# A change to a kernel

A Trainium2 kernel in Tile for eight cores. Each change is traced through the code before it is run; then its result is given, and at the end why.

## The inputs

From the reference program:

~~~python
D_MODEL = 2048
BATCH = 1
SEQ = 1024
DEPTH = 1
CHUNK = 64
Q_BLOCK = 128
N_MIXERS = 4
BRANCH = D_MODEL
EPS = 1e-6
NEG_INF = -1e30
DIFF_V_DIM = 256
DIFF_HEADS = BRANCH // DIFF_V_DIM
DIFF_QK_DIM = DIFF_V_DIM // 2
BAND_HEAD_DIM = 64
BAND_HEADS = BRANCH // BAND_HEAD_DIM
BAND_PAST_CHUNKS = 8
BAND_PAST = BAND_PAST_CHUNKS * CHUNK
BAND_LEN = BAND_PAST + CHUNK
REL_CLIP = 256
FOX_HEAD_DIM = 128
FOX_HEADS = BRANCH // FOX_HEAD_DIM
POOL_WINDOWS = (2, 4, 8, 16)
POOL_GROUP = BRANCH // len(POOL_WINDOWS)
kernel_name = "hybrid_interleaved_streaming_encoder"
_drawn_inputs = setup_float32
def setup_float32(seed: int = 0) -> dict:
    key = jax.random.key(0)
    ks = jax.random.split(key, 24)
    f32 = jnp.float32
    def nrm(k, shape, scale):
        return jax.random.normal(k, shape, f32) * scale
    D, W = D_MODEL, BRANCH
    return {
        "x": nrm(ks[0], (BATCH, SEQ, D), 1.0),
        "c": nrm(ks[1], (BATCH, D), 1.0),
        "ada_w": nrm(ks[2], (DEPTH, D, 3 * D), 0.5 * D ** -0.5),
        "ada_b": nrm(ks[3], (DEPTH, 3 * D), 0.02),
        "norm_pre": 1.0 + nrm(ks[4], (DEPTH, D), 0.05),
        "norm_post": 1.0 + nrm(ks[5], (DEPTH, D), 0.05),
        "diff_w_in": nrm(ks[6], (D, 4 * W), D ** -0.5),
        "diff_w_out": nrm(ks[7], (W, D), W ** -0.5),
        "diff_lambda_q1": nrm(ks[8], (DIFF_QK_DIM,), 0.1),
        "diff_lambda_k1": nrm(ks[9], (DIFF_QK_DIM,), 0.1),
        "diff_lambda_q2": nrm(ks[10], (DIFF_QK_DIM,), 0.1),
        "diff_lambda_k2": nrm(ks[11], (DIFF_QK_DIM,), 0.1),
        "diff_subln": 1.0 + nrm(ks[12], (DIFF_V_DIM,), 0.05),
        "band_w_in": nrm(ks[13], (D, 4 * W), D ** -0.5),
        "band_w_out": nrm(ks[14], (W, D), W ** -0.5),
        "band_rel_bias": nrm(ks[15], (BAND_HEADS, 2 * REL_CLIP + 1), 0.5),
        "fox_w_in": nrm(ks[16], (D, 4 * W + FOX_HEADS), D ** -0.5),
        "fox_w_out": nrm(ks[17], (W, D), W ** -0.5),
        "fox_forget_bias": 2.0 + nrm(ks[18], (FOX_HEADS,), 0.5),
        "pool_w_in": nrm(ks[19], (D, 2 * W), D ** -0.5),
        "pool_w_out": nrm(ks[20], (W, D), W ** -0.5),
        "pool_group_w": nrm(ks[21], (len(POOL_WINDOWS), POOL_GROUP, POOL_GROUP), POOL_GROUP ** -0.5),
        "pool_scale": 1.0 + nrm(ks[22], (W,), 0.1),
    }
def setup_float32(seed=0):
    import zlib
    import numpy as np
    out = dict(_drawn_inputs(seed))
    spreads = {}
    factors = {'norm_pre': 3.249,
     'norm_post': 3.669,
     'diff_lambda_q1': 6.293,
     'diff_lambda_k1': 8.0,
     'diff_lambda_q2': 6.444,
     'diff_lambda_k2': 5.28,
     'diff_subln': 4.149}
    for name, (base, spread) in spreads.items():
        noise = np.random.default_rng([zlib.crc32(name.encode()), seed]).standard_normal(out[name].shape)
        drawn = base * np.exp(spread * noise) if base else spread * noise
        out[name] = __import__('jax').numpy.asarray(drawn.astype(out[name].dtype))
    for name, factor in factors.items():
        out[name] = (out[name] * factor).astype(out[name].dtype)
    return out
def setup_inputs():
    return {k: jnp.asarray(v).astype(jnp.bfloat16) for k, v in setup_float32(0).items()}
~~~

## The kernel

This version passes the check below.

~~~python
from contextlib import ExitStack
import concourse.bass as bass
from concourse import mybir
ALL = [list(range(8))]
ACT = mybir.ActivationFunctionType
ALU = mybir.AluOpType
AX = mybir.AxisListType
BF = mybir.dt.bfloat16
F32 = mybir.dt.float32
D = 2048
S = 1024
KT = 16
EPS = 1e-6
LAMBDA_INIT = 0.8 - 0.6
QK_SCALE = 128 ** -0.5
def input_shard_spec():
    return {}
def kernel(tc, ins, outs):
    nc = tc.nc
    out = outs[0]
    x = ins["x"][0]
    ada_w = ins["ada_w"][0]
    ada_b = ins["ada_b"]
    w_in = ins["diff_w_in"]
    w_out = ins["diff_w_out"]
    with ExitStack() as ctx:
        const = ctx.enter_context(tc.sbuf_pool(name="const", bufs=1))
        big = ctx.enter_context(tc.sbuf_pool(name="big", bufs=1))
        wk = ctx.enter_context(tc.sbuf_pool(name="wk", bufs=2))
        st = ctx.enter_context(tc.sbuf_pool(name="st", bufs=4))
        early_ctx = ExitStack()
        early = early_ctx.enter_context(tc.sbuf_pool(name="early", bufs=1))
        ps_acc = ctx.enter_context(tc.psum_pool(name="ps_acc", bufs=2))
        ps_s = ctx.enter_context(tc.psum_pool(name="ps_s", bufs=2))
        ps_o = ctx.enter_context(tc.psum_pool(name="ps_o", bufs=2))
        def acc(shape, dt, name):
            return ps_acc.tile(shape, dt, name=name, tag="acc")
        def spb(shape, dt, name):
            return ps_s.tile(shape, dt, name=name, tag="sp")
        def ob(shape, dt, name):
            return ps_o.tile(shape, dt, name=name, tag="o")
        pid = nc.sync.partition_id()
        c0 = nc.sync.snap(pid * 256)
        r16 = nc.sync.snap(pid * 16)
        identf = const.tile([128, 128], F32, name="identf")
        nc.gpsimd.memset(identf[:], 0.0)
        nc.gpsimd.affine_select(
            out=identf[:], in_=identf[:], pattern=[[-1, 128]], compare_op=ALU.not_equal,
            fill=1.0, base=0, channel_multiplier=1)
        ident = const.tile([128, 128], BF, name="ident")
        nc.vector.tensor_copy(ident[:], identf[:])
        quad = const.tile([128, 128], F32, name="quad")
        nc.gpsimd.memset(quad[:], 0.0)
        for b in range(-96, 97, 32):
            nc.gpsimd.affine_select(
                out=quad[:], in_=quad[:], pattern=[[-1, 128]], compare_op=ALU.not_equal,
                fill=1.0, base=b, channel_multiplier=1)
        half = const.tile([128, 1], F32, name="half")
        nc.vector.memset(half[:], -0.5)
        mq = const.tile([1, 128], BF, name="mq")
        nc.vector.memset(mq[:], 0.0)
        nc.vector.memset(mq[:, 0:64], 1.0)
        mk = const.tile([1, 64], BF, name="mk")
        nc.vector.memset(mk[:], -1e30)
        ones = const.tile([1, 32], BF, name="ones")
        nc.vector.memset(ones[:], 1.0)
        cg = const.tile([32, 128], BF, name="cg")
        nc.sync.dma_start(out=cg[0:16, :], in_=ins["c"][0].rearrange("(a b) -> a b", b=128))
        nc.sync.dma_start(out=cg[16:32, :], in_=ins["norm_pre"][0].rearrange("(a b) -> a b", b=128))
        lqk = early.tile([128, 4, 128], BF, name="lqk")
        for i, nme in enumerate(("q1", "k1", "q2", "k2")):
            nc.scalar.dma_start(out=lqk[:, i, :],
                                in_=ins["diff_lambda_" + nme][:].unsqueeze(0).to_broadcast([128, 128]))
        gsub = const.tile([128, 256], BF, name="gsub")
        nc.scalar.dma_start(out=gsub[:], in_=ins["diff_subln"][:].unsqueeze(0).to_broadcast([128, 256]))
        xown = early.tile([128, D], BF, name="xown")
        nc.sync.dma_start(out=xown[:], in_=x.rearrange("(t r) c -> t r c", t=8)[:, bass.ds(r16, 16), :])
        ada = early.tile([128, KT, 2, 256], BF, name="ada")
        adag = early.tile([128, KT, 256], BF, name="adag")
        w_sb = big.tile([128, KT, 4, 256], BF, name="w_sb", tag="w_sb")
        aw = ada_w.rearrange("(kt p) n -> p kt n", p=128)
        ww = w_in.rearrange("(kt p) n -> p kt n", p=128)
        for k in range(0, KT, 4):
            for g in range(2):
                nc.sync.dma_start(out=ada[:, k:k + 4, g, :],
                                  in_=aw[:, k:k + 4, bass.ds(c0 + g * D, 256)])
        brow = const.tile([1, 3, 256], BF, name="brow")
        nc.sync.dma_start(out=brow[:], in_=ada_b.rearrange("o (g c) -> o g c", g=3)[:, :, bass.ds(c0, 256)])
        def load_w(g, fence):
            if fence is not None:
                nc.vector.tensor_copy(w_sb[0:1, 0, g, 0:1], fence)
            nc.sync.dma_start(out=w_sb[:, :, g, :], in_=ww[:, :, bass.ds(c0 + g * D, 256)])
        load_w(2, None)
        cgp = ob([128, 32], BF, "cgp")
        nc.tensor.transpose(cgp[:], cg[:], ident[0:32, 0:32])
        cgs = const.tile([128, 32], F32, name="cgs")
        nc.vector.tensor_copy(cgs[:], cgp[:])
        th = const.tile([128, KT], F32, name="th")
        nc.scalar.activation(th[:], cgs[:, 0:16], ACT.Tanh, scale=0.5)
        cact = const.tile([128, KT], BF, name="cact")
        nc.vector.tensor_scalar(th[:], th[:], 0.5, 0.5, ALU.mult, ALU.add)
        nc.vector.tensor_tensor(cact[:], th[:], cgs[:, 0:16], ALU.mult)
        hT = big.tile([128, 64, 16, KT], BF, name="hT")
        orecv = [big.tile([32, 8, 256], BF, name=f"orecv{b}") for b in range(4)]
        mall = const.tile([8, 512], BF, name="mall")
        gall = const.tile([1, 8, 256], BF, name="gall")
        HP = [(0, 1), (1, 2), (2, 4), (4, 8)]
        cc1 = ExitStack()
        cc = cc1.enter_context(tc.collective(
            replica_groups=ALL, shared_outs=[hT[:], mall[:], gall[:]] + [o[:] for o in orecv[0:3]],
            sems=2 + len(HP) + 3))
        sem_mod, sem_gate = cc.sems[0:2]
        sem_h = cc.sems[2:2 + len(HP)]
        sem_o = list(cc.sems[2 + len(HP):])
        mp = acc([1, 512], F32, "mp")
        for k in range(KT):
            nc.tensor.matmul(mp[:], lhsT=cact[:, k:k + 1], rhs=ada[:, k, :, :],
                             start=(k == 0), stop=(k == KT - 1))
        mrow = const.tile([1, 512], BF, name="mrow")
        nc.vector.tensor_tensor(mrow[:], mp[:], brow[:, 0:2, :].rearrange("p a b -> p (a b)"), ALU.add)
        n = cc.remote_dma_broadcast_einops(mall[:], mrow[:], remote_sem=sem_mod, repeat="R p c -> S (R p) c")
        cc.wait_inc(sem_mod, n, acquire=[mall[:]])
        ss = st.tile([128, 1], F32, name="ss")
        junk = early.tile([128, D], BF, name="junk")
        nc.scalar.activation(junk[:], xown[:], ACT.Square, scale=D ** -0.5, accum_out=ss[:])
        nc.vector.tensor_scalar(ss[:], ss[:], EPS, None, ALU.add)
        rs = st.tile([128, 1], F32, name="rs")
        nc.gpsimd.tensor_tensor(rs[:], ss[:], half[:], ALU.pow)
        xnf = early.tile([128, D], F32, name="xnf")
        nc.vector.tensor_scalar(xnf[:], xown[:], rs[:], None, ALU.mult)
        xp = []
        for q in range(2):
            tp = spb([128, 8, 128], F32, "tp")
            for kk in range(8):
                k = q * 8 + kk
                nc.tensor.transpose(tp[:, kk, :], xnf[:, k * 128:(k + 1) * 128], identf[:])
            xp.append(tp)
        modp = ob([128, 4, 8], BF, "modp")
        for j in range(4):
            nc.tensor.transpose(modp[:, j, :], mall[:, j * 128:(j + 1) * 128], ident[0:8, 0:8])
        acol = const.tile([128, 8, 2], F32, name="acol")
        bcol = const.tile([128, 8, 2], F32, name="bcol")
        nc.vector.tensor_copy(bcol[:], modp[:, 0:2, :].rearrange("p j r -> p r j"))
        nc.vector.tensor_scalar(acol[:], modp[:, 2:4, :].rearrange("p j r -> p r j"), 1.0, None, ALU.add)
        nc.vector.tensor_tensor(acol[:], acol[:], cgs[:, 16:32].rearrange("p (r j) -> p r j", j=2), ALU.mult)
        acol2 = acol[:].rearrange("p r j -> p (r j)")
        bcol2 = bcol[:].rearrange("p r j -> p (r j)")
        def send_h(i, ho):
            ta, tb = HP[i]
            tot = 0
            for t in range(ta, tb):
                tot += cc.remote_dma_broadcast_einops(
                    hT[:, t * 8:(t + 1) * 8].rearrange("p r j k -> p r (j k)"),
                    ho[:, t - ta].rearrange("p j k -> p (j k)"),
                    remote_sem=sem_h[i], repeat="R p c -> S p R c")
            cc.wait_inc(sem_h[i], tot, acquire=[hT[:, ta * 8:tb * 8]])
        def cols(c):
            return c.unsqueeze(1).to_broadcast([128, 32, c.shape[1]])
        hown01 = early.tile([128, 2, 16, KT], BF, name="hown01")
        hown23 = early.tile([128, 2, 16, KT], BF, name="hown23")
        hown47 = early.tile([128, 4, 16, KT], BF, name="hown47")
        for n01, ho in enumerate((hown01, hown23)):
            hm = early.tile([128, 32, KT], F32, name=f"hm{n01}")
            for q in range(2):
                nc.vector.tensor_tensor(
                    hm[:, :, q * 8:(q + 1) * 8],
                    xp[q][:, :, n01 * 32:(n01 + 1) * 32].rearrange("p k j -> p j k"),
                    cols(acol2[:, q * 8:(q + 1) * 8]), ALU.mult)
            nc.vector.tensor_tensor(ho[:].rearrange("p t j k -> p (t j) k"), hm[:], cols(bcol2), ALU.add)
            if n01 == 0:
                send_h(0, ho[:, 0:1])
                send_h(1, ho[:, 1:2])
        load_w(3, hown23[0:1, 0, 0, 0:1])
        send_h(2, hown23)
        for k in range(KT):
            src = xp[k // 8][:, k % 8, 64:128].rearrange("p (t j) -> p t j", j=16)
            nc.scalar.activation(hown47[:, :, :, k], src, ACT.Identity,
                                 scale=acol2[:, k:k + 1], bias=bcol2[:, k:k + 1])
            if k == 11:
                load_w(1, hown47[0:1, 0, 0, 0:1])
                load_w(0, hown47[0:1, 0, 0, 0:1])
        send_h(3, hown47)
        nc.sync.dma_start(out=adag[:], in_=aw[:, :, bass.ds(c0 + 2 * D, 256)])
        gpost = const.tile([128, 512], BF, name="gpost")
        for g in range(4):
            nc.sync.dma_start(out=gpost[g * 32:(g + 1) * 32, :],
                              in_=ins["norm_post"][:, g * 512:(g + 1) * 512].to_broadcast([32, 512]))
        xres = big.tile([128, 4, 512], BF, name="xres")
        for t in range(8):
            for g in range(4):
                p0 = g * 32 + (t % 2) * 16
                nc.sync.dma_start(
                    out=xres[p0:p0 + 16, t // 2, :],
                    in_=x[bass.ds(r16 + t * 128, 16), g * 512:(g + 1) * 512])
        lprod = early.tile([128, 2, 128], F32, name="lprod")
        lqk4 = lqk[:].rearrange("p (a b) c -> p a b c", b=2)
        nc.vector.tensor_tensor(lprod[:], lqk4[:, :, 0, :], lqk4[:, :, 1, :], ALU.mult)
        ls = const.tile([128, 2], F32, name="ls")
        nc.vector.reduce_sum(ls[:], lprod[:], axis=AX.X)
        le = const.tile([128, 2], F32, name="le")
        nc.scalar.activation(le[:], ls[:], ACT.Exp)
        neglam = const.tile([128, 1], F32, name="neglam")
        nc.vector.tensor_tensor(neglam[:], le[:, 1:2], le[:, 0:1], ALU.subtract)
        nc.vector.tensor_scalar(neglam[:], neglam[:], -LAMBDA_INIT, None, ALU.add)
        gs = const.tile([128, 256], BF, name="gs")
        nc.vector.tensor_scalar(gs[:], gsub[:], 0.5 * (1.0 - LAMBDA_INIT), None, ALU.mult)
        qkT = big.tile([128, 4, S], BF, name="qkT")
        v_sb = big.tile([128, 8, 256], BF, name="v_sb")
        zg = big.tile([128, 8, 256], BF, name="zg")
        def evac_v(t, p):
            nc.vector.tensor_copy(v_sb[:, t, :], p)
        def evac_z(t, p):
            tz = wk.tile([128, 256], F32, name="tz")
            nc.scalar.activation(tz[:], p, ACT.Tanh, scale=0.5)
            sz = wk.tile([128, 256], BF, name="sz")
            nc.vector.scalar_tensor_tensor(sz[:], tz[:], 1.0, p, ALU.add, ALU.mult)
            nc.gpsimd.tensor_tensor(zg[:, t, :], sz[:], gs[:], ALU.mult)
        def proj(t, ga, gb):
            p = acc([128, (gb - ga) * 256], F32, "pvz")
            for k in range(KT):
                nc.tensor.matmul(p[:], lhsT=hT[:, t * 8:(t + 1) * 8, :, k], rhs=w_sb[:, k, ga:gb, :],
                                 start=(k == 0), stop=(k == KT - 1))
            return p
        def proj_vz(t):
            p = proj(t, 2, 4)
            evac_v(t, p[:, 0:256])
            evac_z(t, p[:, 256:512])
        def proj_qk(b):
            for m in (0, 2, 1, 3):
                p = acc([128, 512], F32, "pqk")
                g, mm = divmod(m, 2)
                for k in range(KT):
                    nc.tensor.matmul(p[:], lhsT=w_sb[:, k, g, mm * 128:(mm + 1) * 128],
                                     rhs=hT[:, b * 32:(b + 1) * 32, :, k],
                                     start=(k == 0), stop=(k == KT - 1))
                nc.scalar.activation(qkT[:, m, b * 512:(b + 1) * 512], p[:], ACT.Copy,
                                     scale=QK_SCALE if g == 0 else 1.0)
        def scores(i):
            nk = (i + 1) * 128
            sums = st.tile([128, 2], F32, name="sums")
            mx = st.tile([128, 2], F32, name="mx")
            P = []
            for m in range(2):
                sp = spb([128, 1024], F32, "sp")
                for c in range(0, nk, 512):
                    w = min(512, nk - c)
                    last = c + w == nk
                    nc.tensor.matmul(sp[:, c:c + w], lhsT=qkT[:, m, i * 128:(i + 1) * 128],
                                     rhs=qkT[:, 2 + m, c:c + w], start=True, stop=not last)
                    if last:
                        nc.tensor.matmul(sp[:, nk - 64:nk], lhsT=mq[:], rhs=mk[:], start=False, stop=True)
                nc.vector.tensor_reduce(mx[:, m:m + 1], sp[:, 0:nk], axis=AX.X, op=ALU.max, negate=True)
                pm = wk.tile([128, S], BF, name=f"pm{m}")
                nc.scalar.activation(pm[:, 0:nk], sp[:, 0:nk], ACT.Exp, bias=mx[:, m:m + 1],
                                     accum_out=sums[:, m:m + 1])
                P.append(pm)
            return P, sums
        def attend(i, cc, P, sums):
            nk = (i + 1) * 128
            tot = st.tile([128, 2], F32, name="tot")
            nc.vector.reciprocal(tot[:], sums[:])
            nl = st.tile([128, 1], F32, name="nl")
            nc.vector.tensor_tensor(nl[:], tot[:, 1:2], neglam[:], ALU.mult)
            nc.vector.tensor_scalar(P[1][:, 0:nk], P[1][:, 0:nk], nl[:], None, ALU.mult)
            at = P[0]
            nc.vector.scalar_tensor_tensor(at[:, 0:nk], P[0][:, 0:nk], tot[:, 0:1], P[1][:, 0:nk],
                                           ALU.mult, ALU.add)
            atp = ob([128, S], BF, "atp")
            for kb in range(i + 1):
                nc.tensor.transpose(atp[:, kb * 128:(kb + 1) * 128], at[:, kb * 128:(kb + 1) * 128], ident[:])
            aT = wk.tile([128, S], BF, name="aT")
            nc.scalar.copy(aT[:, 0:nk], atp[:, 0:nk])
            op = ob([128, 256], F32, "op")
            for kb in range(i + 1):
                nc.tensor.matmul(op[:], lhsT=aT[:, kb * 128:(kb + 1) * 128], rhs=v_sb[:, kb, :],
                                 start=(kb == 0), stop=(kb == i))
            oss = st.tile([128, 1], F32, name="oss")
            junk2 = wk.tile([128, 256], BF, name="junk2", tag="jk")
            nc.scalar.activation(junk2[:], op[:], ACT.Square, scale=1.0 / 16, accum_out=oss[:])
            nc.vector.tensor_scalar(oss[:], oss[:], EPS, None, ALU.add)
            ors = st.tile([128, 1], F32, name="ors")
            nc.gpsimd.tensor_tensor(ors[:], oss[:], half[:], ALU.pow)
            og = wk.tile([128, 256], BF, name="og", bufs=4)
            nc.vector.scalar_tensor_tensor(og[:], op[:], ors[:], zg[:, i, :], ALU.mult, ALU.mult)
            b, t = divmod(i, 2)
            n = cc.remote_dma_broadcast_einops(orecv[b][t * 16:(t + 1) * 16, :, :], og[:], remote_sem=sem_o[b],
                                               rearrange="R (S j) c -> S j R c")
            if t == 1:
                cc.wait_inc(sem_o[b], 2 * n, acquire=[orecv[b][:]])
        G = const.tile([128, 512], BF, name="G")
        def gate():
            gp = acc([1, 256], F32, "gp")
            for k in range(KT):
                nc.tensor.matmul(gp[:], lhsT=cact[:, k:k + 1], rhs=adag[:, k, :],
                                 start=(k == 0), stop=(k == KT - 1))
            grow = const.tile([1, 256], BF, name="grow")
            nc.vector.tensor_tensor(grow[:], gp[:], brow[:, 2, :], ALU.add)
            n = cc.remote_dma_broadcast_einops(gall[:], grow[:], remote_sem=sem_gate, repeat="R p c -> S p R c")
            cc.wait_inc(sem_gate, n, acquire=[gall[:]])
        def gate2():
            gflat = gall[:].rearrange("p r c -> p (r c)")
            gb = acc([128, 512], F32, "gb")
            for g in range(4):
                nc.tensor.matmul(gb[g * 32:(g + 1) * 32, :], lhsT=ones[:],
                                 rhs=gflat[:, g * 512:(g + 1) * 512], start=True, stop=True,
                                 tile_position=(0, g * 32))
            nc.vector.tensor_tensor(G[:], gb[:], gpost[:], ALU.mult)
        def out_proj(b):
            orows = orecv[b][:].rearrange("p r c -> p (r c)")
            if b % 2 == 0:
                op = acc([128, KT, 32], BF, "orp")
                yp = acc([128, 512], F32, "yp")
            else:
                both = spb([128, 1024], F32, "both")
                yp = both[:, 0:512]
                op = both[:, 512:768].bitcast(BF).rearrange("p (k j) -> p k j", j=32)
            for k in range(KT):
                nc.tensor.transpose(op[:, k, :], orows[:, k * 128:(k + 1) * 128], ident[0:32, 0:32])
            oT = wk.tile([128, KT, 32], BF, name="oT")
            nc.vector.tensor_copy(oT[:], op[:])
            for k in range(KT):
                for g in range(4):
                    nc.tensor.matmul(yp[g * 32:(g + 1) * 32, :], lhsT=oT[:, k, :],
                                     rhs=wo[k // 4][:, k % 4, g * 512:(g + 1) * 512],
                                     start=(k == 0), stop=(k == KT - 1), tile_position=(0, g * 32))
            junk3 = wk.tile([128, 512], BF, name="junk3", tag="jk")
            yss = st.tile([128, 1], F32, name="yss")
            nc.scalar.activation(junk3[:], yp, ACT.Square, scale=D ** -0.5, accum_out=yss[:])
            yg = wk.tile([128, 512], F32, name="yg")
            nc.vector.tensor_tensor(yg[:], yp, G[:], ALU.mult)
            ssp = ob([128, 1], F32, "ssp")
            nc.tensor.matmul(ssp[:], lhsT=quad[:], rhs=yss[:], start=True, stop=True)
            yv = st.tile([128, 1], F32, name="yv")
            nc.vector.tensor_scalar(yv[:], ssp[:], EPS, None, ALU.add)
            yrs = st.tile([128, 1], F32, name="yrs")
            nc.gpsimd.tensor_tensor(yrs[:], yv[:], half[:], ALU.pow)
            fin = wk.tile([128, 512], BF, name="fin")
            nc.vector.scalar_tensor_tensor(fin[:], yg[:], yrs[:], xres[:, b, :], ALU.mult, ALU.add)
            n = cc.remote_dma_broadcast_einops(every[:, b], fin[:], remote_sem=sem_f[b],
                                               repeat="R p c -> S p R c")
            cc.wait_inc(sem_f[b], n, acquire=[every[:, b]])
            for g in range(4):
                for t in range(2):
                    r0 = b * 256 + t * 128
                    p0 = g * 32 + t * 16
                    nc.sync.dma_start(
                        out=out[0, r0:r0 + 128, g * 512:(g + 1) * 512].rearrange("(r j) c -> j r c", j=16),
                        in_=every[p0:p0 + 16, b, :, :])
        for g, ev in ((2, evac_v), (3, evac_z)):
            for t in range(2):
                ev(t, proj(t, g, g + 1)[:])
        proj_vz(2)
        proj_vz(3)
        proj_qk(0)
        gate()
        early_ctx.close()
        late = ctx.enter_context(tc.sbuf_pool(name="late", bufs=1, reuse_waits="tile"))
        wov = w_out.rearrange("(kt p) n -> p kt n", p=128)
        wo = []
        for k in range(0, KT, 4):
            wot = late.tile([128, 4, D], BF, name=f"wo{k}")
            nc.sync.dma_start(out=wot[:], in_=wov[:, k:k + 4, :])
            wo.append(wot)
        for i in range(4):
            attend(i, cc, *scores(i))
        proj_qk(1)
        gate2()
        proj_vz(4)
        s4 = scores(4)
        proj_vz(5)
        attend(4, cc, *s4)
        s5 = scores(5)
        proj_vz(6)
        attend(5, cc, *s5)
        s6 = scores(6)
        proj_vz(7)
        cc1.close()
        every = big.tile([128, 4, 8, 512], BF, name="every", tag="w_sb")
        with tc.collective(replica_groups=ALL, shared_outs=[orecv[3][:], every[:]], sems=5) as cc:
            sem_o.append(cc.sems[0])
            sem_f = cc.sems[1:5]
            attend(6, cc, *s6)
            attend(7, cc, *scores(7))
            for b in range(4):
                out_proj(b)
~~~

## The check

Each version is built for the chip and then run in the instruction-level simulator with its race detector on. The run must end, and the outputs must be finite and agree with the reference within bounds. A version can fail by a data race, a semaphore race, a deadlock, NaN or inf, wrong values, a read of memory that it has not written, or a refusal by the build. The simulator fills memory that was never written with NaN and refuses most reads of bytes that still belong to an earlier tile. Tile gives a tile its slot at its first write; tiles of one tag take their slots in the order in which the code first writes them, while other ready work may be reordered; a deadlock over slots is found when the kernel is built.

## Change 1, to the kernel above

~~~diff
--- before.py
+++ after.py
@@ -1,6 +1,7 @@
 from contextlib import ExitStack
 import concourse.bass as bass
 from concourse import mybir
+from concourse.libnrt import PhysicalAddress, get_dma_mask_from_physical, logical_to_physical_core_id
 ALL = [list(range(8))]
 ACT = mybir.ActivationFunctionType
 ALU = mybir.AluOpType
@@ -67,14 +68,10 @@
         cg = const.tile([32, 128], BF, name="cg")
         nc.sync.dma_start(out=cg[0:16, :], in_=ins["c"][0].rearrange("(a b) -> a b", b=128))
         nc.sync.dma_start(out=cg[16:32, :], in_=ins["norm_pre"][0].rearrange("(a b) -> a b", b=128))
-        lqk = early.tile([128, 4, 128], BF, name="lqk")
-        for i, nme in enumerate(("q1", "k1", "q2", "k2")):
-            nc.scalar.dma_start(out=lqk[:, i, :],
-                                in_=ins["diff_lambda_" + nme][:].unsqueeze(0).to_broadcast([128, 128]))
-        gsub = const.tile([128, 256], BF, name="gsub")
-        nc.scalar.dma_start(out=gsub[:], in_=ins["diff_subln"][:].unsqueeze(0).to_broadcast([128, 256]))
         xown = early.tile([128, D], BF, name="xown")
         nc.sync.dma_start(out=xown[:], in_=x.rearrange("(t r) c -> t r c", t=8)[:, bass.ds(r16, 16), :])
+        brow = const.tile([1, 3, 256], BF, name="brow")
+        nc.sync.dma_start(out=brow[:], in_=ada_b.rearrange("o (g c) -> o g c", g=3)[:, :, bass.ds(c0, 256)])
         ada = early.tile([128, KT, 2, 256], BF, name="ada")
         adag = early.tile([128, KT, 256], BF, name="adag")
         w_sb = big.tile([128, KT, 4, 256], BF, name="w_sb", tag="w_sb")
@@ -84,13 +81,17 @@
             for g in range(2):
                 nc.sync.dma_start(out=ada[:, k:k + 4, g, :],
                                   in_=aw[:, k:k + 4, bass.ds(c0 + g * D, 256)])
-        brow = const.tile([1, 3, 256], BF, name="brow")
-        nc.sync.dma_start(out=brow[:], in_=ada_b.rearrange("o (g c) -> o g c", g=3)[:, :, bass.ds(c0, 256)])
-        def load_w(g, fence):
+        def load_w(g, k0, k1, fence):
             if fence is not None:
-                nc.vector.tensor_copy(w_sb[0:1, 0, g, 0:1], fence)
-            nc.sync.dma_start(out=w_sb[:, :, g, :], in_=ww[:, :, bass.ds(c0 + g * D, 256)])
-        load_w(2, None)
+                nc.vector.tensor_copy(w_sb[0:1, k0, g, 0:1], fence)
+            nc.sync.dma_start(out=w_sb[:, k0:k1, g, :], in_=ww[:, k0:k1, bass.ds(c0 + g * D, 256)])
+        load_w(2, 0, KT, None)
+        load_w(3, 0, 8, None)
+        wz = const.tile([128, 512], BF, name="wz")
+        nc.vector.memset(wz[:], 0.0)
+        warm = spb([128, 512], F32, "warm")
+        for _ in range(13):
+            nc.tensor.matmul(warm[:], lhsT=wz[:, 0:128], rhs=wz[:], start=True, stop=True)
         cgp = ob([128, 32], BF, "cgp")
         nc.tensor.transpose(cgp[:], cg[:], ident[0:32, 0:32])
         cgs = const.tile([128, 32], F32, name="cgs")
@@ -113,11 +114,13 @@
         sem_h = cc.sems[2:2 + len(HP)]
         sem_o = list(cc.sems[2 + len(HP):])
         mp = acc([1, 512], F32, "mp")
+        nc.tensor.matmul(mp[:], lhsT=ones[:, 0:1], rhs=brow[:, 0:2, :], start=True, stop=False)
         for k in range(KT):
             nc.tensor.matmul(mp[:], lhsT=cact[:, k:k + 1], rhs=ada[:, k, :, :],
-                             start=(k == 0), stop=(k == KT - 1))
+                             start=False, stop=(k == KT - 1))
         mrow = const.tile([1, 512], BF, name="mrow")
-        nc.vector.tensor_tensor(mrow[:], mp[:], brow[:, 0:2, :].rearrange("p a b -> p (a b)"), ALU.add)
+        nc.vector.tensor_copy(mrow[:, 0:256], mp[:, 0:256])
+        nc.scalar.copy(mrow[:, 256:512], mp[:, 256:512])
         n = cc.remote_dma_broadcast_einops(mall[:], mrow[:], remote_sem=sem_mod, repeat="R p c -> S (R p) c")
         cc.wait_inc(sem_mod, n, acquire=[mall[:]])
         ss = st.tile([128, 1], F32, name="ss")
@@ -154,44 +157,48 @@
                     ho[:, t - ta].rearrange("p j k -> p (j k)"),
                     remote_sem=sem_h[i], repeat="R p c -> S p R c")
             cc.wait_inc(sem_h[i], tot, acquire=[hT[:, ta * 8:tb * 8]])
-        def cols(c):
-            return c.unsqueeze(1).to_broadcast([128, 32, c.shape[1]])
-        hown01 = early.tile([128, 2, 16, KT], BF, name="hown01")
-        hown23 = early.tile([128, 2, 16, KT], BF, name="hown23")
-        hown47 = early.tile([128, 4, 16, KT], BF, name="hown47")
-        for n01, ho in enumerate((hown01, hown23)):
-            hm = early.tile([128, 32, KT], F32, name=f"hm{n01}")
+        def cols(c, n):
+            return c.unsqueeze(1).to_broadcast([128, n, c.shape[1]])
+        hown = []
+        for i, (ta, tb) in enumerate(HP[0:3]):
+            n = (tb - ta) * 16
+            ho = early.tile([128, tb - ta, 16, KT], BF, name=f"hown{i}")
+            hm = early.tile([128, n, KT], F32, name=f"hm{i}")
             for q in range(2):
                 nc.vector.tensor_tensor(
                     hm[:, :, q * 8:(q + 1) * 8],
-                    xp[q][:, :, n01 * 32:(n01 + 1) * 32].rearrange("p k j -> p j k"),
-                    cols(acol2[:, q * 8:(q + 1) * 8]), ALU.mult)
-            nc.vector.tensor_tensor(ho[:].rearrange("p t j k -> p (t j) k"), hm[:], cols(bcol2), ALU.add)
-            if n01 == 0:
-                send_h(0, ho[:, 0:1])
-                send_h(1, ho[:, 1:2])
-        load_w(3, hown23[0:1, 0, 0, 0:1])
-        send_h(2, hown23)
+                    xp[q][:, :, ta * 16:tb * 16].rearrange("p k j -> p j k"),
+                    cols(acol2[:, q * 8:(q + 1) * 8], n), ALU.mult)
+            nc.vector.tensor_tensor(ho[:].rearrange("p t j k -> p (t j) k"), hm[:], cols(bcol2, n), ALU.add)
+            send_h(i, ho)
+            if i == 0:
+                load_w(3, 8, KT, hm[0:1, 0, 0:1])
+        load_w(1, 0, KT, ho[0:1, 0, 0, 0:1])
+        load_w(0, 0, KT, ho[0:1, 0, 0, 0:1])
+        hown47 = early.tile([128, 4, 16, KT], BF, name="hown47")
         for k in range(KT):
             src = xp[k // 8][:, k % 8, 64:128].rearrange("p (t j) -> p t j", j=16)
             nc.scalar.activation(hown47[:, :, :, k], src, ACT.Identity,
                                  scale=acol2[:, k:k + 1], bias=bcol2[:, k:k + 1])
-            if k == 11:
-                load_w(1, hown47[0:1, 0, 0, 0:1])
-                load_w(0, hown47[0:1, 0, 0, 0:1])
         send_h(3, hown47)
+        lqk = early.tile([128, 4, 128], BF, name="lqk")
+        for i, nme in enumerate(("q1", "k1", "q2", "k2")):
+            nc.sync.dma_start(out=lqk[:, i, :],
+                              in_=ins["diff_lambda_" + nme][:].unsqueeze(0).to_broadcast([128, 128]))
+        gsub = const.tile([128, 256], BF, name="gsub")
+        nc.sync.dma_start(out=gsub[:], in_=ins["diff_subln"][:].unsqueeze(0).to_broadcast([128, 256]))
         nc.sync.dma_start(out=adag[:], in_=aw[:, :, bass.ds(c0 + 2 * D, 256)])
         gpost = const.tile([128, 512], BF, name="gpost")
         for g in range(4):
             nc.sync.dma_start(out=gpost[g * 32:(g + 1) * 32, :],
                               in_=ins["norm_post"][:, g * 512:(g + 1) * 512].to_broadcast([32, 512]))
         xres = big.tile([128, 4, 512], BF, name="xres")
-        for t in range(8):
-            for g in range(4):
-                p0 = g * 32 + (t % 2) * 16
+        for g in range(4):
+            for t in range(2):
+                p0 = g * 32 + t * 16
                 nc.sync.dma_start(
-                    out=xres[p0:p0 + 16, t // 2, :],
-                    in_=x[bass.ds(r16 + t * 128, 16), g * 512:(g + 1) * 512])
+                    out=xres[p0:p0 + 16, :, :],
+                    in_=x.rearrange("(b t r) c -> t r b c", b=4, t=2)[t, bass.ds(r16, 16), :, g * 512:(g + 1) * 512])
         lprod = early.tile([128, 2, 128], F32, name="lprod")
         lqk4 = lqk[:].rearrange("p (a b) c -> p a b c", b=2)
         nc.vector.tensor_tensor(lprod[:], lqk4[:, :, 0, :], lqk4[:, :, 1, :], ALU.mult)
@@ -305,7 +312,7 @@
                                  rhs=gflat[:, g * 512:(g + 1) * 512], start=True, stop=True,
                                  tile_position=(0, g * 32))
             nc.vector.tensor_tensor(G[:], gb[:], gpost[:], ALU.mult)
-        def out_proj(b):
+        def out_body(b):
             orows = orecv[b][:].rearrange("p r c -> p (r c)")
             if b % 2 == 0:
                 op = acc([128, KT, 32], BF, "orp")
@@ -323,6 +330,8 @@
                     nc.tensor.matmul(yp[g * 32:(g + 1) * 32, :], lhsT=oT[:, k, :],
                                      rhs=wo[k // 4][:, k % 4, g * 512:(g + 1) * 512],
                                      start=(k == 0), stop=(k == KT - 1), tile_position=(0, g * 32))
+            return yp
+        def out_norm(b, yp):
             junk3 = wk.tile([128, 512], BF, name="junk3", tag="jk")
             yss = st.tile([128, 1], F32, name="yss")
             nc.scalar.activation(junk3[:], yp, ACT.Square, scale=D ** -0.5, accum_out=yss[:])
@@ -334,18 +343,33 @@
             nc.vector.tensor_scalar(yv[:], ssp[:], EPS, None, ALU.add)
             yrs = st.tile([128, 1], F32, name="yrs")
             nc.gpsimd.tensor_tensor(yrs[:], yv[:], half[:], ALU.pow)
-            fin = wk.tile([128, 512], BF, name="fin")
-            nc.vector.scalar_tensor_tensor(fin[:], yg[:], yrs[:], xres[:, b, :], ALU.mult, ALU.add)
-            n = cc.remote_dma_broadcast_einops(every[:, b], fin[:], remote_sem=sem_f[b],
-                                               repeat="R p c -> S p R c")
-            cc.wait_inc(sem_f[b], n, acquire=[every[:, b]])
-            for g in range(4):
-                for t in range(2):
-                    r0 = b * 256 + t * 128
-                    p0 = g * 32 + t * 16
-                    nc.sync.dma_start(
-                        out=out[0, r0:r0 + 128, g * 512:(g + 1) * 512].rearrange("(r j) c -> j r c", j=16),
-                        in_=every[p0:p0 + 16, b, :, :])
+            fin = every[:, b, 0, :]
+            nc.vector.scalar_tensor_tensor(fin, yg[:], yrs[:], xres[:, b, :], ALU.mult, ALU.add)
+        def to_rank0(bs):
+            for arm in tc.SwitchCoreId([mybir.EngineType.Pool], n=512):
+                rank = arm.logical % 8
+                if rank == 0:
+                    for b in bs:
+                        cc.wait_inc(sem_f[b], arrivals, acquire=[every[:, b]])
+                else:
+                    node = arm.node_id_4
+                    dst = logical_to_physical_core_id(arm.logical - rank, node)
+                    pa = PhysicalAddress.from_phys(dst, node_id=node)
+                    mask = get_dma_mask_from_physical(arm.pa.phys, dst)
+                    for b in bs:
+                        cc.remote_dma(every[:, b, rank, :], every[:, b, 0, :], remote_sem=sem_f[b],
+                                      pid=pa.pnc, routing_id=pa.rid, dma_engine_mask=mask)
+            for b in bs:
+                for g in range(4):
+                    for t in range(2):
+                        r0 = b * 256 + t * 128
+                        p0 = g * 32 + t * 16
+                        nc.sync.dma_start(
+                            out=out[0, r0:r0 + 128, g * 512:(g + 1) * 512].rearrange("(r j) c -> j r c", j=16),
+                            in_=every[p0:p0 + 16, b, :, :])
+        arrivals = sum(
+            bin(get_dma_mask_from_physical(logical_to_physical_core_id(r, 0), logical_to_physical_core_id(0, 0))).count("1")
+            for r in range(1, 8))
         for g, ev in ((2, evac_v), (3, evac_z)):
             for t in range(2):
                 ev(t, proj(t, g, g + 1)[:])
@@ -381,5 +405,14 @@
             sem_f = cc.sems[1:5]
             attend(6, cc, *s6)
             attend(7, cc, *scores(7))
-            for b in range(4):
-                out_proj(b)
+            y0 = out_body(0)
+            out_norm(0, y0)
+            y1 = out_body(1)
+            out_norm(1, y1)
+            y2 = out_body(2)
+            to_rank0((0, 1))
+            out_norm(2, y2)
+            y3 = out_body(3)
+            to_rank0((2,))
+            out_norm(3, y3)
+            to_rank0((3,))
~~~

### Trace

1. The hunks in order.
 - An import of `PhysicalAddress`, `get_dma_mask_from_physical`, `logical_to_physical_core_id`.
 - The `lqk` and `gsub` loads leave the scalar queue and come later on sync; `brow` loads earlier.
 - `load_w` takes a k range. `w_sb` group 3 is loaded in halves 0:8 and 8:16. New `wz` in const (1 KiB) and `warm` in PSUM tag "sp", with 13 matmuls.
 - The bias goes into `mp` by a matmul of `ones` and `brow`; `mrow` is written in halves by VectorE and ScalarE.
 - `hown01`/`hown23` become `hown0..2` and `hm0..2`; the fences for groups 3, 1 and 0 move.
 - `xres` is loaded by 8 DMAs instead of 32.
 - `out_proj` splits into `out_body` and `out_norm`; `fin` is now `every[:, b, 0, :]`.
 - The final broadcast becomes `to_rank0`: a switch on Pool, `remote_dma` from seven ranks, and a wait on rank 0 on `sem_f[b]` for `arrivals`.
 - The tail is reordered.

2. Loads of `w_sb`. Group 2 is loaded whole, group 3 k 0:8 at once, and k 8:16 after a copy of `hm[0:1, 0, 0:1]` into `w_sb[0:1, 8, 3, 0:1]`. Both views are [1, 1], and an fp32 to bf16 copy on VectorE is legal. The DMA then covers that element, a WAW pair that Tile orders. Groups 1 and 0 copy `ho[0:1, 0, 0, 0:1]`; after the loop `ho` is `hown2`, already written. Every k of each of the four groups is written before `proj` reads it.

3. Does the sync queue close a cycle through the fence? The second half of group 3 waits for `hm0`, which waits for `acol`, hence for `mall`. `mall` needs `ada`, `brow`, `cg`, all issued earlier on sync. What follows on sync feeds nothing in that chain. Closed.

4. Warm-up. `wz` is zeroed before its 13 matmuls, each K=128, M=128, N=512, one bank. `warm` takes the first "sp" slot, `tp` for q=0 the second, and `tp` for q=1 the first again. `warm` has no reader, so its slot frees after the last matmul. The two `tp` tiles stay live until `hown47` is done, and no "sp" tile is written between. No slot cycle.

5. The bias. `lhsT=ones[:, 0:1]` is [1, 1] and `rhs=brow[:, 0:2, :]` is [1, 2, 256] into 512 columns. The first matmul has start=True and covers all 512 columns; the sixteen others have start=False, the last stop=True. Value: bias plus sum, as before. `gate` still reads `brow[:, 2, :]`.

6. Can `tensor_copy(mrow[:, 0:256], mp[:, 0:256])` and `scalar.copy(mrow[:, 256:512], mp[:, 256:512])` collide? The Trainium skill, on PSUM, says that two engines reading one bank and quadrant at once collide, disjoint columns included. Tile orders every pair of engines in one bank of a tensor, so the two reads run one after the other. `mrow` is complete when the broadcast reads it.

7. `hown`. i=0: n=16, `xp[q][:, :, 0:16]` viewed [128, 16, 8], with `acol2[:, q * 8:(q + 1) * 8]` broadcast to [128, 16, 8]. i=1: columns 16:32. i=2: columns 32:64, n=32, `ho` [128, 2, 16, 16]. `send_h(i, ho)` indexes `ho[:, t - ta]`, 0 to 0, 0 to 0, 0 to 1. The semaphores are still `sem_h[0..2]`, each waited for its own total. `hown47` covers 64:128 and goes to `sem_h[3]`. The tiles keep their bytes in total: `hm` 1024+1024+2048 = 4096 as before.

8. `lqk` and `gsub` are written by DMA before `lprod` and `gs` read them, and before `early_ctx.close()`. Const grows by 1024 bytes for `wz`, while wk loses `fin`, 2 × 1024. Space shrinks.

9. `xres`. x row = b·256 + t·128 + r16 + r, to partition g·32 + t·16 + r, block b. The old t8 = 2b + t gave row r16 + t8·128, partition g·32 + (t8 % 2)·16, block t8 // 2. Identical; shapes [16, 4, 512] on both sides.

10. PSUM in the tail. `out_body(0)` takes both "acc" slots. `out_norm(0)` reads `yp`, so both are free before `out_body(2)`. `out_body(1)` and `out_body(3)` take "sp" slots. `y2` is held over `to_rank0((0, 1))`, which takes no PSUM. `ssp` uses "o". No cycle.

11. The semaphores. Rank 0 waits on `sem_f[b]` for `arrivals`, the number of mask bits summed over ranks 1 to 7; each of these sends once per b with the mask of that same function. One total over all senders leaves no wait that a subset can meet. Whether `remote_dma` adds one per mask bit is not in the printed lines. `logical_to_physical_core_id(r, 0)` fixes the node at 0 while the arm uses `arm.node_id_4`; for eight cores of one chip on node 0 the two agree.

12. Can Pool on rank 0 block what the others need? While it waits for b=0 and 1, the peers need from other cores only data sent earlier in the code, such as the `orecv` data of `attend`, to finish blocks 0 and 1. `out_norm(2)` of a peer needs nothing from rank 0's switch. Later waits have the same shape. No cycle.

13. Who writes `every`? On rank 0, slot 0 by its own `fin`, slot r by rank r. `fin` is local, and no remote write names slot 0. A peer reads its own slot 0 after `fin` by Tile's dependency, and no later line rewrites it. Opening the collective with `shared_outs=[..., every[:]]` comes after the last `w_sb` reads, as for the old broadcast.

14. Ranks 1 to 7 also run `in_=every[p0:p0 + 16, b, :, :]`, and there slots 1 to 7 get no write at all. Is that a refused read? `every` is 4·8·512·2 = 32768 bytes per partition, and `w_sb` 16·4·256·2 = 32768, so each byte was once filled with weights and is not NaN. Its slot passed to `every`, which the collective names whole among its outputs, so the bytes have left `w_sb` by allocation. A check that tags each byte by its last writer would still refuse this read; the printed lines do not show that tag. The copies of `out` on ranks 1 to 7 hold finite garbage in seven eighths of the rows. Whether they are compared is not shown; this point stays open.

15. On rank 0 the sync DMA reads `every[:, b]` after the acquire in the Pool arm, an access that Tile sees on `every`. Rows: (r j) with j the partition inside 16 and r the rank, matching r16 = pid·16. Correct.

16. Weighing. Every path into rank 0's output is ordered and has the right values. The riskiest access is the output read on ranks 1 to 7, a possible stale read or wrong copy; it is harmless if rank 0's output is the one that counts and allocation decides ownership, which `shared_outs=[orecv[3][:], every[:]]` supports. The forecast is a narrow pass, with a read of another tile's bytes as the next likeliest result.

Verdict before the run: it passes the check (chance of passing: 56 in 100).

### Result

The version read memory that it had not written, or went out of bounds.

~~~text
concourse.bass_interp.WorkerFailure: Worker process crashed during simulation: 2 (exit code 1), 3 (exit code 1), 4 (exit code 1), 5 (exit code 1), 6 (exit code 1), 7 (exit code 1), 8 (exit code 1)
Worker 2 raised RuntimeError: Attempt to read data for sbuf tensor every_1024 (id: 148) accessed memory that's potentially conflicting with
- w_sb_168 (line 77, id: 18)
(The other workers' errors are in this exception's `raised`, and on stderr.)
~~~

## Why change 1 failed

Another version passed the same check. Against the failing version:

~~~diff
--- before.py
+++ after.py
@@ -346,11 +346,12 @@
             fin = every[:, b, 0, :]
             nc.vector.scalar_tensor_tensor(fin, yg[:], yrs[:], xres[:, b, :], ALU.mult, ALU.add)
         def to_rank0(bs):
-            for arm in tc.SwitchCoreId([mybir.EngineType.Pool], n=512):
+            for arm in tc.SwitchCoreId([mybir.EngineType.Pool, mybir.EngineType.SP], n=512):
                 rank = arm.logical % 8
                 if rank == 0:
                     for b in bs:
                         cc.wait_inc(sem_f[b], arrivals, acquire=[every[:, b]])
+                        write_out(b)
                 else:
                     node = arm.node_id_4
                     dst = logical_to_physical_core_id(arm.logical - rank, node)
@@ -359,14 +360,14 @@
                     for b in bs:
                         cc.remote_dma(every[:, b, rank, :], every[:, b, 0, :], remote_sem=sem_f[b],
                                       pid=pa.pnc, routing_id=pa.rid, dma_engine_mask=mask)
-            for b in bs:
-                for g in range(4):
-                    for t in range(2):
-                        r0 = b * 256 + t * 128
-                        p0 = g * 32 + t * 16
-                        nc.sync.dma_start(
-                            out=out[0, r0:r0 + 128, g * 512:(g + 1) * 512].rearrange("(r j) c -> j r c", j=16),
-                            in_=every[p0:p0 + 16, b, :, :])
+        def write_out(b):
+            for g in range(4):
+                for t in range(2):
+                    r0 = b * 256 + t * 128
+                    p0 = g * 32 + t * 16
+                    nc.sync.dma_start(
+                        out=out[0, r0:r0 + 128, g * 512:(g + 1) * 512].rearrange("(r j) c -> j r c", j=16),
+                        in_=every[p0:p0 + 16, b, :, :])
         arrivals = sum(
             bin(get_dma_mask_from_physical(logical_to_physical_core_id(r, 0), logical_to_physical_core_id(0, 0))).count("1")
             for r in range(1, 8))
~~~

The rule comes from the check text and the message: most reads of bytes that still belong to an earlier tile are refused. `every` takes the slot of tag "w_sb", 4·8·512·2 = 32768 bytes per partition, the same as `w_sb`.

In the failing version each core writes only slot 0, through `fin = every[:, b, 0, :]`. Slots 1 to 7 are filled only on rank 0, by the peers' `cc.remote_dma(every[:, b, rank, :], ...)`. Yet after the switch every core runs `in_=every[p0:p0 + 16, b, :, :]`, which reads all eight slots. On ranks 1 to 7 seven of them still hold weights. The seven workers named, 2 to 8, fit ranks 1 to 7. The message names no instruction. The only other read, `every[:, b, 0, :]`, has its writer, and the repair, which changes only where the output DMAs run, passes; so the output DMA is the reader.

In the passing kernel the `repeat="R p c -> S p R c"` broadcast filled all slots on every core.

The repair puts `write_out(b)` in the `rank == 0` arm and adds `mybir.EngineType.SP`, the engine of `nc.sync`. The stale read is gone: a cure, not a silencing. By the code, the same read on a chip would copy old weights into `out` on seven cores (not run). Whether that harms the result depends on whether `out` is per core, which is not printed.

The trace in hindsight. Step 14 found the place: "Ranks 1 to 7 also run `in_=every[p0:p0 + 16, b, :, :]`, and there slots 1 to 7 get no write at all." It then let "the bytes have left `w_sb` by allocation" stand against the refusal, and step 16 leaned on `shared_outs=[orecv[3][:], every[:]]`. Allocation is not a write, and the check's text already said that most reads of bytes that still belong to an earlier tile are refused. The equal 32768 bytes rule out NaN but make the conflict with `w_sb` certain.

Step 12 is false where it has Pool on rank 0 waiting: here, on `sem_f[b]`, `cc.wait_inc` without `block_collective=True` executes nothing and holds no engine. Its finding of no cycle still stands. Step 15 holds for rank 0, because a dependent after the join waits for the largest count over the arms.

Step 14's second concern, garbage in `out` on ranks 1 to 7, is absent from the passing version, where those ranks do not run `write_out`.

To carry over. When a broadcast to all cores becomes a send to one, list for every other core the slots still written and make each later read of the buffer run only where all its slots have a writer; most reads of a reused slot holding finite old bytes are still refused.
